# Three-block network with sparse attention and a chunked RWKV-style recurrence

A Trainium2 kernel in Tile, and a series of changes to it. Each change is traced through the code, then its result is given.

The kernel keeps activations transposed in [128, 256] tiles and multiplies them by weights split into a high and a low float32r part, summing the partial products in PSUM. Its blocks are Python generators that yield between steps, and helpers such as `run` and `weave` decide in which order their instructions are issued. In `rwkv`, masked gram matrices are formed per chunk of 128 tokens, a unit triangular matrix is inverted from 16×16 diagonal blocks upwards, and a loop over two chunks forms `R0`, `U`, the state `S0` and the normalised output `Y`. Working tiles share the 28 slots of tag `m2`, the 30 of tag `s` and the four PSUM slots of tag `pm`. Tile orders the engines by the tiles that they read and write, and frees a slot once every access of its tile is done.

## The inputs

The reference program's inputs, by name, type and shape:

~~~text
x: float32 [1, 256, 1024]
c: float32 [1, 1024]
ada_w: float32 [2, 1024, 3072]
ada_b: float32 [2, 3072]
norm_g: float32 [2, 1024]
even_in_w: float32 [1, 1024, 5120]
pool_w: float32 [1, 4, 256, 256]
pool_scale: float32 [1, 1024]
sgu_norm_g: float32 [1, 1024]
sgu_w: float32 [1, 8, 128, 128]
sgu_b: float32 [1, 8, 128]
even_out_w: float32 [1, 2048, 1024]
odd_in_w: float32 [1, 1024, 7184]
gla_gate_w: float32 [1, 16, 512]
gla_gate_b: float32 [1, 512]
gla_norm_g: float32 [1, 4, 256]
odd_out_w: float32 [1, 2048, 1024]
final_g: float32 [1024]
p_2: float32 [1, 1, 256, 256]
mix_pre_norm_2: float32 [1, 1024]
w_in_2: float32 [1, 1024, 6048]
rwkv_mu_2: float32 [1, 1696]
rwkv_w0_2: float32 [1, 512]
rwkv_w2_2: float32 [1, 32, 512]
rwkv_a0_2: float32 [1, 512]
rwkv_a2_2: float32 [1, 32, 512]
rwkv_g2_2: float32 [1, 96, 512]
rwkv_k_k_2: float32 [1, 512]
rwkv_k_a_2: float32 [1, 512]
rwkv_r_k_2: float32 [1, 8, 64]
rwkv_ln_w_2: float32 [1, 512]
rwkv_ln_b_2: float32 [1, 512]
w_attn_up_2: float32 [1, 256, 1024]
w_rwkv_up_2: float32 [1, 512, 1024]
w_out_2: float32 [1, 1024, 1024]
mix_post_norm_2: float32 [1, 1024]
ffn_pre_norm_2: float32 [1, 1024]
w_ff_in_2: float32 [1, 1024, 4096]
w_ff_out_2: float32 [1, 4096, 1024]
ffn_post_norm_2: float32 [1, 1024]
w_ple_2: float32 [1, 256, 1024]
w_ple_gate_2: float32 [1, 1024, 1024]
ple_post_norm_2: float32 [1, 1024]
~~~

## The kernel

This version passes the check below. Parts that the changes do not touch are left out, as marked.

~~~python
import math
from contextlib import ExitStack, contextmanager
import numpy as np
import concourse.bass as bass
import concourse.tile as tile
from concourse import mybir
from concourse._compat import with_exitstack
F32 = mybir.dt.float32
F32R = mybir.dt.float32r
I32 = mybir.dt.int32
AF = mybir.ActivationFunctionType
ALU = mybir.AluOpType
PSUM = bass.MemoryType.PSUM
P = 128
T = 256
D = 1024
NK = D // P
CHUNK = 1024
EPS = 1e-6
GN_EPS = 64e-5
DECAY_C = math.exp(-0.5)
PITCH = 16 * 512 + 16
VECS = [
    ("norm_g0", 8), ("norm_g1", 8), ("ada_b0", 24), ("ada_b1", 24),
    ("pool_scale", 8), ("sgu_g", 8), ("gate_b", 4), ("gla_g", 8), ("final_g", 8),
# ... lines 26 to 29 left out
VOFF = {}
# ... lines 31 to 34 left out
NVEC = _o
CONSTS = (
    [("ident", 128), ("ones", 128)],
    [("negones", 128), ("ntri", 128), ("glascan", 256), ("glamask", 512)],
    [("bd", 128), ("sel", 2), ("armask", 256), ("blk", 2), ("eye16", 256), ("attm", 768)],
    [("band", 4 * 272)],
)
COFF = {}
for _g, _l in enumerate(CONSTS):
    _o = 0
    for _n, _w in _l:
        COFF[_n] = (_g, _o, _w)
        _o += _w
NCONST = [sum(w for _, w in l) for l in CONSTS]
def _names(prefix, n):
    return [prefix + str(i) for i in range(n)]
CHUNKS = sum((_names(p, n) for p, n in [
    ("ada0_", 24), ("ada1_", 24), ("even_v", 8), ("even_a", 8), ("even_u", 8), ("pool", 2),
    ("even_g", 16), ("even_o", 16), ("sq", 8), ("sk", 8), ("sv", 8), ("gq", 4), ("gk", 4), ("gv", 8),
    ("odd_g", 16), ("odd_o", 16), ("rr", 4), ("rk", 4), ("rv", 4), ("aq", 6), ("ak", 6), ("av", 6),
    ("gate", 16), ("attn_up", 2), ("rwkv_up", 4), ("w_out", 8), ("ff_in", 32), ("ff_out", 32),
    ("ple", 2), ("ple_g", 8),
]), [])
CIDX = {n: i for i, n in enumerate(CHUNKS)}
def _consts():
    p = np.arange(P)[:, None]
    f = np.arange(P)[None, :]
    z = {}
    z["ident"] = (p == f)
    z["ones"] = np.ones((P, P))
    z["negones"] = -np.ones((P, P))
    z["ntri"] = -(p >= f).astype(np.float64)
    z["bd"] = (p // 64 == f // 64)
    z["sel"] = (p // 64 == np.arange(2)[None, :])
    z["armask"] = np.concatenate([p < f, p <= f], 1)
    z["blk"] = p % 32 // 16 == np.arange(2)[None, :]
    z["eye16"] = np.tile(np.eye(16).reshape(1, 256), (P, 1))
    z["glamask"] = np.tile((p % 64) <= np.arange(64)[None, :], (1, 8))
    def valid(t, s):
        d = t - s
        return [(d >= 0) & (d <= 128), (d >= 0) & (d % 4 == 0), (d >= 0) & (d % 16 == 0)]
    m1 = np.concatenate(valid(p + 128, np.arange(T)[None, :]), 1)
    z["attm"] = np.where(m1, 0.0, -1e30)
    inv = np.float32(10000.0) ** (-np.arange(0, 64, 2, dtype=np.float32) / np.float32(64))
    ang = np.arange(T, dtype=np.float32)[None, :] * inv.astype(np.float32)[np.arange(P) % 32][:, None]
    rope = np.concatenate([np.cos(ang), np.where(p % 64 < 32, -1.0, 1.0) * np.sin(ang)], 1)
    band = np.zeros((P, 4, 272))
    for g, w in enumerate((2, 4, 8, 16)):
        for a, t0, n, s0 in ((0, 0, 144, 0), (144, P, P, P)):
            d = t0 + np.arange(n)[None, :] - s0 - p
            count = np.minimum(t0 + np.arange(n) + 1, w)[None, :]
            band[:, g, a:a + n] = np.where((d >= 0) & (d < w), 1.0 / count, 0.0) - (d == 0)
    z["band"] = band.reshape(P, 4 * 272)
    z["glascan"] = np.tile((np.arange(T) % 64 != 0)[None, :], (P, 1))
    return [np.concatenate([np.asarray(z[n], np.float32).reshape(P, w) for n, w in l], 1)
            for l in CONSTS] + [rope.astype(np.float32)]
def _pack(inp):
    a = {k: np.asarray(v) for k, v in inp.items()}
    f32 = np.float32
    def col(v, w):
        v = v.reshape(-1)
        if v.size < w * P:
            v = np.concatenate([v, np.zeros(w * P - v.size, v.dtype)])
        return v.reshape(w, P).T
    mu = a["rwkv_mu_2"][0]
# ... lines 100 to 110 left out
    }
    vec = np.concatenate([col(vals[n], w) for n, w in VECS], 1)
    def rows(m, n):
        if m.shape[0] < n:
            m = np.concatenate([m, np.zeros((n - m.shape[0],) + m.shape[1:], m.dtype)])
        return m
    def kt(m):
        k = m.shape[0] // P
        return m.reshape(k, P, -1).transpose(1, 0, 2).reshape(P, -1)
    odd = a["odd_in_w"][0]
    win = a["w_in_2"][0]
    lora = np.concatenate([
        rows(np.concatenate([a["rwkv_w2_2"][0], a["rwkv_a2_2"][0]]), P),
        rows(a["rwkv_g2_2"][0], P),
    ], 1)
    mid = np.concatenate([kt(odd[:, 2048:2064]), kt(win[:, 3840:3904]), kt(win[:, 3904:4000])], 1)
    ch = {}
    def cols(name, m, n=P):
        for i in range(m.shape[1] // n):
            ch[name + str(i)] = kt(m[:, i * n:(i + 1) * n])
    def cols_k(name, m, n=P):
        r = CHUNK * P // n
        nb = m.shape[0] // r
        for i in range(m.shape[1] // n):
            for b in range(nb):
                ch[name + str(i * nb + b)] = kt(m[b * r:(b + 1) * r, i * n:(i + 1) * n])
# ... lines 137 to 155 left out
    cols("aq", win[:, 0:768])
    cols("ak", win[:, 768:1536])
    cols_k("av", win[:, 1536:2304], T)
    cols("rr", win[:, 2304:2816])
    cols("rk", win[:, 2816:3328])
    cols("rv", win[:, 3328:3840])
    cols("gate", win[:, 4000:6048])
# ... lines 163 to 169 left out
    cst = _consts()
    wall = np.empty((len(CHUNKS), P, CHUNK), f32)
    for n, i in CIDX.items():
        wall[i] = ch[n]
    return {
        "wall": wall,
        "xt": kt(a["x"][0].T),
        "pt": kt(a["p_2"][0, 0].T),
        "vec": vec,
        "c": a["c"],
# ... lines 180 to 189 left out
        "rope": cst[4],
    }
DBG = None
NY1, NY2, RA, RB, RC, RD = 6, 6, 10, 17, 27, 44
class Net:
    def __init__(self, ctx, tc, dram, out):
        self.tc, self.nc = tc, tc.nc
        self.d, self.out_d = dram, out
        self.cst = {}
        self.ctx = ctx
        pool = lambda n, b, **k: ctx.enter_context(tc.tile_pool(name=n, bufs=b, **k))
        self.kp = pool("kp", 1)
        self.wst = pool("wst", 4)
        self.wsp = pool("wsp", 3)
        self.s = pool("s", 30)
        self.hp = pool("hp", 10)
        self.ps = pool("ps", 4, space=PSUM)
        self.pm = pool("pm", 4, space=PSUM)
        self.dr = pool("dr", 1, space=bass.MemoryType.DRAM)
        self.uid = 0
        self.stage = "in"
        self.pinned = False
        self.last = {}
    def nm(self, s="t"):
        self.uid += 1
        return "%s_%s_%d" % (self.stage, s, self.uid)
    def v(self, name, i=0, n=1, p0=0, p1=P):
        o, w = VOFF[name]
        return self.vec[p0:p1, o + i:o + i + n]
    def k(self, name):
        g, o, w = COFF[name]
        return self.cst[g][:, o:o + w]
    def load_consts(self, g, pool):
        self.cst[g] = pool.tile([P, NCONST[g]], F32, name="cst%d" % g)
        (self.dma if g == 0 else self.nc.scalar.dma_start)(self.cst[g], self.d["cst%d" % g])
    def s1(self, name="s"):
        return self.s.tile([P, T], F32, tag="s", name=self.nm(name))
    def psum(self, n=512, name="ps"):
        return self.ps.tile([P, n], F32, tag="ps", name=self.nm(name))
    def pmisc(self, shape=(P, 512)):
        return self.pm.tile(list(shape), F32, tag="pm", name=self.nm("pm"))
    def m2(self, name="m", shape=(P, 512)):
        t = self.sp.tile([P, 512], F32, tag="m2", name=self.nm(name), bufs=28)
        return t if len(shape) == 2 else t.rearrange("p (a b) -> p a b", b=shape[-1])
    def b4(self, name="b", n=T):
        t = self.sp.tile([P, 1032], F32, tag="b4", name=self.nm(name), bufs=10)
        w = 1032 if n == P + 1 else 1024
        return t[:, 0:w].rearrange("p (a b) -> p a b", b=n)
    def tiny(self, n, dt=F32):
        return self.tp.tile([P, n], dt, tag="tiny%d" % n, name=self.nm("tn"))
    def mm(self, out, lhsT, rhs, start, stop):
        self.nc.tensor.matmul(out, lhsT, rhs, start=start, stop=stop)
    def o(self, ins):
        if self.pinned:
            self.tc.keep_in_program_order(ins)
        self.last[ins.ins.engine] = ins
    @contextmanager
    def behind(self):
        with ExitStack() as st:
            for ins in list(self.last.values()):
                st.enter_context(self.tc.issue_after(ins.ins))
            yield
    def dma(self, out, src):
        ins = self.nc.sync.dma_start(out, src)
        if self.pinned:
            self.tc.keep_in_program_order(ins)
    def tt(self, out, a, b, op=ALU.mult):
        self.o(self.nc.vector.tensor_tensor(out=out, in0=a, in1=b, op=op))
    def ts(self, out, a, s1, s2=None, op0=ALU.mult, op1=ALU.add):
        if s2 is None:
            self.o(self.nc.vector.tensor_scalar(out=out, in0=a, scalar1=s1, scalar2=None, op0=op0))
        else:
            self.o(self.nc.vector.tensor_scalar(out=out, in0=a, scalar1=s1, scalar2=s2, op0=op0, op1=op1))
    def stt(self, out, a, s, b, op0=ALU.mult, op1=ALU.mult):
        self.o(self.nc.vector.scalar_tensor_tensor(out=out, in0=a, scalar=s, in1=b, op0=op0, op1=op1))
    def act(self, out, a, func=AF.Copy, **k):
        self.o(self.nc.scalar.activation(out=out, in_=a, func=func, **k))
    def dbg(self, name, ap):
        if DBG is not None and name in DBG:
            self.nc.gpsimd.dma_start(DBG[name], ap)
    def load_mid(self, o, n):
        st = self.wst.tile([P, CHUNK], F32, tag="wst", name=self.nm("wst"))
        self.nc.sync.dma_start(st[:, 0:n], self.d["mid"][:, o:o + n])
        return st
    def load(self, name, pool=None):
        st = (pool or self.wst).tile([P, CHUNK], F32, tag="wst", name=self.nm("wst"))
        self.dma(st, self.d["wall"][CIDX[name]])
        return st
    def split_w(self, st, n=CHUNK, pool=None):
        hi = (pool or self.wsp).tile([P, CHUNK], F32R, tag="whi", name=self.nm("whi"))
        lo = (pool or self.wsp).tile([P, CHUNK], F32R, tag="wlo", name=self.nm("wlo"))
        self.act(hi[:, 0:n], st[:, 0:n])
        self.tt(lo[:, 0:n], st[:, 0:n], hi[:, 0:n].bitcast(F32), ALU.subtract)
        return hi, lo
    def weights(self, name, kt, pool=None):
        hi, lo = self.split_w(self.load(name), pool=pool)
        r = lambda t: t.rearrange("p (k n) -> p k n", k=kt)
        return r(hi), r(lo)
    def weights_mid(self, o, n):
        hi, lo = self.split_w(self.load_mid(o, NK * n), NK * n)
        return tuple(t[:, 0:NK * n].rearrange("p (k n) -> p k n", k=NK) for t in (hi, lo))
    def hl_tile(self, pool=None, tag="hl"):
        if pool == "m2":
            return self.sp.tile([P, 2, T], F32R, tag="m2", name=self.nm("mhl"), bufs=28)
        return (pool or self.hp).tile([P, 2, T], F32R, tag=tag, name=self.nm(tag))
    def split(self, src, pool=None, tag="hl"):
        t = self.hl_tile(pool, tag)
        self.act(t[:, 0, :], src)
        self.tt(t[:, 1, :], src, t[:, 0, :].bitcast(F32), ALU.subtract)
        return t
    def acc_T(self, acc, w, xs, m0, m1, k0=0, first=True, last=True):
        hi, lo = w
        n = len(xs)
        for k, x in enumerate(xs):
            wh, wl = hi[:, k0 + k, m0:m1], lo[:, k0 + k, m0:m1]
            self.mm(acc, wh, x[:, 0, :], first and k == 0, False)
            self.mm(acc, wh, x[:, 1, :], False, False)
            self.mm(acc, wl, x[:, 0, :], False, last and k == n - 1)
    def acc_tok(self, acc, w, xs, j, n0, n1, k0=0, first=True, last=True):
        hi, lo = w
        n = len(xs)
# ... lines 311 to 349 left out
    @staticmethod
    def run(*gens):
        for g in gens:
            for _ in g:
                pass
# ... lines 355 to 365 left out
    @staticmethod
    def weave(a, b, num, den):
        n = 0
        for _ in a:
            n += num
            while n >= den:
                next(b, None)
                n -= den
            yield
        for _ in b:
            yield
# ... lines 377 to 411 left out
    def all_sums(self, state):
        ps = self.pmisc((P, T))
        self.mm(ps, self.k("ones"), state[0], True, True)
        return ps
    def table(self, name):
        self.tc.keep_in_program_order(self.nc.scalar.preload_act_table_set(name))
# ... lines 418 to 435 left out
    def col_sums(self, state):
        ps = self.pmisc((P, 2))
        for j in range(2):
            self.mm(ps[:, j:j + 1], state[0][:, j * P:(j + 1) * P], self.k("ones")[:, 0:1], True, True)
        return ps
    def ada_row(self, l, part, k):
        w = self.load("ada%d_%d" % (l, 8 * part + k), self.ast)
        self.o(self.nc.vector.scalar_tensor_tensor(out=w, in0=w, scalar=0.5, in1=self.sc, op0=ALU.mult,
                                                   op1=ALU.mult, accum_out=self.ada[:, l, part, k:k + 1]))
    def ada_gen(self, l, parts):
        for part, k in parts:
            self.ada_row(l, part, k)
            yield
    def ada_gate(self, l):
        self.tt(self.ada[:, l, 2, :], self.ada[:, l, 2, :], self.v("ada_b%d" % l, 16, 8), ALU.add)
    def pools(self, *specs):
        st = ExitStack()
        out = [st.enter_context(self.tc.tile_pool(name=self.nm(n), bufs=b, reuse_waits="tile"))
               for n, b in specs]
        return st, out
    def build(self):
        nc, kp = self.nc, self.kp
        self.vec = kp.tile([P, NVEC], F32, name="vec")
        self.ada = kp.tile([P, 2, 3, 8], F32, name="ada")
        self.tp = self.ctx.enter_context(self.tc.tile_pool(name="tiny", bufs=6))
        ada_st, (ap,) = self.pools(("ap", 1))
        self.sc = ap.tile([P, D], F32, name="sc")
        self.b1 = kp.tile([P, 2, 8], F32, name="b1")
        self.eps = kp.tile([P, 1], F32, name="eps")
        nc.gpsimd.memset(self.eps, EPS)
        st, self.even_pools = self.pools(("sp", 1), ("yp", 16), ("pp", 6), ("pw", 1), ("ast", 5))
        self.even_st = st
        cb = self.even_pools[-1].tile([P, D], F32, tag="wst", name="cb")
        self.pinned = True
        nc.scalar.preload_act_table_set("silu_and_others")
        self.dma(cb, self.d["c"].partition_broadcast(P).rearrange("p a c -> p (a c)"))
        self.x = [self.s1("x") for _ in range(NK)]
        for k in range(NK):
            self.dma(self.x[k], self.d["xt"][:, k * T:(k + 1) * T])
        self.load_consts(0, kp)
        self.dma(self.vec, self.d["vec"])
        self.act(self.sc, cb, AF.Tanh, scale=0.5)
        self.table("natural_log_exp_and_others")
        state = []
        for k in range(NK):
            self.sq_add(state, self.x[k])
        self.stt(self.sc, self.sc, 1.0, cb, ALU.add, ALU.mult)
        self.rbc = self.rsqrt_all(self.all_sums(state))
        for l in range(2):
            self.ts(self.b1[:, l, :], self.v("ada_b%d" % l, 8, 8), 1.0, None, op0=ALU.add)
        self.even()
        self.odd()
        ada_st.close()
        self.block2()
    def mod_consts(self, l, k, dst):
        self.stt(dst[:, 0:1], self.ada[:, l, 1, k:k + 1], self.b1[:, l, k:k + 1], self.v("norm_g%d" % l, k),
                 ALU.add, ALU.mult)
        self.tt(dst[:, 1:2], self.ada[:, l, 0, k:k + 1], self.v("ada_b%d" % l, k), ALU.add)
        return dst[:, 0:1], dst[:, 1:2]
# ... lines 495 to 503 left out
    def even(self):
# ... lines 505 to 510 left out
        for f in range(NK):
# ... lines 512 to 518 left out
            hi, lo = (self.wsp.tile([P, 1, CHUNK], F32R, tag=n, name=self.nm(n)) for n in ("whi", "wlo"))
# ... lines 520 to 533 left out
        sbb = sp.tile([P, 8, P], F32, tag="sbb", name="sbb", bufs=1)
        nc.sync.dma_start(sbb, self.d["sgub"].partition_broadcast(P))
        wt = sp.tile([P, 8, P], F32, tag="wt", name="wt", bufs=1)
# ... lines 537 to 540 left out
        def spatial():
            ss = self.tiny(4)
            for i in range(4):
                junk = sp.tile([P, 512], F32, tag="junk", name=self.nm("junk"), bufs=1)
# ... lines 545 to 549 left out
            for i in range(4):
                t = sp.tile([P, 512], F32, tag="vh", name=self.nm("vh"), bufs=4)
# ... lines 552 to 568 left out
        def ev_a(g, j, acc):
            if j == 0:
                ap[g] = sp.tile([P, 2, T], F32, tag="ap", name=self.nm("ap"), bufs=3)
            self.act(ap[g][:, j, :], acc)
# ... lines 573 to 583 left out
        def pooled(g):
            for m in range(2):
                acc = self.psum(T)
                self.acc_T(acc, wpool[g], ph[g], m * P, (m + 1) * P, k0=2 * (g % 2))
                y = self.s1("ya")
                self.act(y, acc, AF.Copy, scale=self.v("pool_scale", 2 * g + m))
                ya.append(y)
        uz = []
        def ev_u(i, acc):
            self.tt(zs[i], acc, zs[i])
            uz.append(zs[i])
        ys = []
        def ev_g(i, acc):
            sil = self.s1("sil")
            self.act(sil, acc, AF.Silu)
            yy = self.s1("yy")
            self.tt(yy, (ya + uz)[i], sil)
            ys.append(self.split(yy, yp, "yhl"))
# ... lines 602 to 626 left out
        def ev_o(i, acc):
            t = self.s1("x1")
            self.stt(t, acc, self.ada[:, 0, 2, i:i + 1], self.x[i], ALU.mult, ALU.add)
            self.sq_add(state1, t)
            x1.append(t)
        ada = [(0, 2, k) for k in range(NK)] + [(1, part, k) for k in range(NK) for part in (1, 0)]
        def adas():
            for a in ada:
                self.ada_row(*a)
                yield
# ... lines 637 to 642 left out
    def odd(self):
# ... lines 644 to 649 left out
        self.gate_w = sp.tile([16, 512], F32, name="gate_w")
        nc.scalar.dma_start(self.gate_w, self.d["gate_w"])
        qs, ks, vs = [], [], {}
        def ev_q(i, acc):
            t = self.s1("sq")
            self.act(t, acc, AF.Copy, scale=128.0 ** -0.5)
            qs.append(t)
        def ev_k(i, acc):
            t = self.s1("sk")
            nc.vector.tensor_copy(t, acc)
            ks.append(t)
        def ev_v(i, j, acc):
            t = self.s1("sv")
            self.act(t, acc)
            vs[i, j] = t
        od, oc = [], []
        def heads(g):
            def one(h):
                yield from self.stick(qs[h], ks[h], [vs[g, j][:, (h % 2) * P:(h % 2 + 1) * P] for j in range(2)], od)
# ... lines 669 to 674 left out
        def proj(g):
            if g > 0:
                yield from self.gemm_T("sq", 2, hs, ev_q, first=2 * g)
            yield from self.gemm_T("sk", 2 if g else 1, hs, ev_k, first=2 * g if g else 1)
            yield from self.gemm_tok("sv", 1, hs, ev_v, first=g)
# ... lines 680 to 690 left out
        def ev_g(i, acc):
            sil = self.s1("sil")
            self.act(sil, acc, AF.Silu)
            yy = self.s1("yy")
            self.tt(yy, (oc + od)[i] if i < 8 else od[i - 8], sil)
            ys[i] = self.split(yy, yp, "yhl")
        self.table("silu_and_others")
        def gates():
            yield from self.gemm_T("odd_g", 8, hs, ev_g, first=8)
# ... lines 700 to 708 left out
        ug = kp_ug = self.kp.tile([P, 8], F32, name="ug")
# ... lines 710 to 737 left out
        self.rbc = self.kp.tile([P, T], F32, name="rbc_u")
# ... lines 739 to 744 left out
        self.r_u = self.kp.tile([P, 2], F32, name="r_u")
# ... lines 746 to 748 left out
    def stick(self, q, k, v, out):
        self.stage = "stick"
        sp, nc = self.sp, self.nc
        L = T + P
# ... lines 753 to 756 left out
        e = sp.tile([P, L], F32, tag="sb", name=self.nm("sbe"), bufs=6)
# ... lines 758 to 761 left out
        n = sp.tile([P, L], F32, tag="sb", name=self.nm("sbn"), bufs=6)
# ... lines 763 to 768 left out
        w = sp.tile([P, L], F32, tag="sb", name=self.nm("sbw"), bufs=6)
# ... lines 770 to 775 left out
        t = sp.tile([P, T], F32, tag="oo", name=self.nm("sbo"), bufs=16)
        nc.vector.tensor_copy(t, o)
        out.append(t)
        yield
    def strict(self, n):
        for a in (0, T):
            b = n[:, a:a + P]
            self.nc.gpsimd.affine_select(out=b, in_=b, pattern=[[1, P]], compare_op=ALU.is_gt, fill=0.0,
                                         base=0, channel_multiplier=-1)
    def gla_in(self, hs):
        self.stage = "gla"
        sp, nc = self.sp, self.nc
        NH = 4
        gq = sp.tile([P, NH, T], F32, tag="gq", name="gq", bufs=1)
        gk = sp.tile([P, NH, T], F32, tag="gk", name="gk", bufs=1)
        gv = [sp.tile([P, 1024], F32, tag="gv", name=self.nm("gv"), bufs=2) for _ in range(2)]
# ... lines 792 to 794 left out
        glr = sp.tile([16, T], F32, tag="glr", name="glr", bufs=1)
        nc.vector.tensor_copy(glr, acc[0:16, :])
        la = sp.tile([P, NH, T], F32, tag="la", name="la", bufs=1)
        e = sp.tile([P, NH, T], F32, tag="lae", name="lae", bufs=1)
        cum = sp.tile([P, NH, T], F32, tag="cum", name="cum", bufs=1)
# ... lines 800 to 827 left out
    def gla(self, out):
        sp, nc = self.sp, self.nc
        NH = 4
# ... lines 831 to 833 left out
        ket = [sp.tile([P, 512], F32, tag="ket", name=self.nm("ket"), bufs=2) for _ in range(2)]
# ... lines 835 to 845 left out
        att = sp.tile([P, 8, P], F32, tag="att", name="att", bufs=1)
# ... lines 847 to 853 left out
        for h in range(NH):
            S = {}
# ... lines 856 to 867 left out
            for u in range(2):
# ... lines 869 to 875 left out
                t = sp.tile([P, T], F32, tag="oo", name=self.nm("oc"), bufs=16)
# ... lines 877 to 896 left out
    def block2(self):
# ... lines 898 to 901 left out
        self.lora = sp.tile([P, 2, 512], F32, name="lora")
# ... lines 903 to 913 left out
        def ev_gate(i, acc):
            t = self.s1("gt")
            self.tt(t, acc, self.rbc)
            self.act(t, t, AF.Tanh, scale=0.5)
            gates[i] = t
# ... lines 919 to 943 left out
        def ev_m(i, acc):
            t = self.s1("mo")
            nc.vector.tensor_copy(t, acc)
            self.sq_add(state, acc)
            mo.append(t)
# ... lines 949 to 981 left out
        def sums():
            for k in range(NK):
                self.sq_add(state1, h1[k])
                yield
        self.run(self.weave(self.gemm_T("ff_in", 29, fs, ev_f, first=3), sums(), 1, 2))
        rf2 = sp.tile([P, T], F32, name="rf2")
        r = self.rsqrt_all(self.all_sums(state1))
        self.tt(rf2, r, r)
        rf4 = sp.tile([P, T], F32, name="rf4")
        self.tt(rf4, rf2, rf2)
        state2, fo = [], []
        def ev_fo(i, acc):
            t = self.s1("fo")
            nc.vector.tensor_copy(t, acc)
            self.sq_add(state2, acc)
            fo.append(t)
# ... lines 998 to 1008 left out
        post = sp.tile([P, D], F32, name="post")
        nc.scalar.dma_start(post, self.d["ple_post"].partition_broadcast(P).rearrange("p a c -> p (a c)"))
        ss = sp.tile([P, 2, 4], F32, name="ss")
        es = {}
        def ev_p(i, j, acc):
            t = self.s1("pth")
            self.act(t, acc, AF.Tanh, scale=0.5)
            e = pe[j][:, i * T:(i + 1) * T]
            self.stt(e, t, 1.0, e, ALU.add, ALU.mult)
            self.act(t, e, AF.Square, scale=0.5, accum_out=ss[:, j, i:i + 1])
            self.tt(e, e, post[:, i * T:(i + 1) * T])
# ... lines 1020 to 1038 left out
        h2t = [sp.tile([P, D], F32, name="h2t%d" % j) for j in range(2)]
# ... lines 1040 to 1059 left out
    def ple_in(self, fp):
        pt = fp.tile([P, 2, T], F32, tag="fhl", name="ptin")
        self.nc.sync.dma_start(pt, self.d["pt"].rearrange("p (k t) -> p k t", k=2))
        xs = [self.split(pt[:, k, :], fp, "fhl") for k in range(2)]
        pe = [self.sp.tile([P, D], F32, name="pe%d" % j) for j in range(2)]
# ... lines 1065 to 1081 left out
    def rwkv_in(self, us, out):
        sp, nc = self.sp, self.nc
        o, n = VOFF["mu_r"][0], 14
        rest = self.kp.tile([P, n], F32, name="mu_rest")
        self.ts(rest, self.vec[:, o:o + n], -1.0, 1.0)
        def shifted(z, name, i, dst, n):
            d = self.s1("shd")
            j = VOFF[name][0] + i - o
            self.act(d[0:n], z[0:n, 1:T + 1], AF.Copy, scale=rest[0:n, j:j + 1])
            self.stt(dst, z[0:n, 0:T], self.v(name, i, p1=n), d[0:n], ALU.mult, ALU.add)
        def padded(acc, n):
            z = self.m2("shz")
            nc.gpsimd.memset(z[:, 0:1], 0.0)
            self.tt(z[0:n, 1:T + 1], acc, self.rbc[0:n, :])
            return z
# ... lines 1097 to 1104 left out
            def ev(i, acc, nme=nme, dst=dst):
                shifted(padded(acc, P), "mu_" + nme, i, dst[:, i, :], P)
# ... lines 1107 to 1112 left out
    def rwkv_prep(self, x):
# ... lines 1114 to 1118 left out
        half = self.kp.tile([P, 16], F32, name="half")
# ... lines 1120 to 1138 left out
        L = self.b4("L", P + 1)
# ... lines 1140 to 1161 left out
        exf = kq.rearrange("p i t -> p (i t)")
        nc.vector.tensor_copy(exf.rearrange("p (a b) -> p a b", b=64), rn.unsqueeze(2).to_broadcast([P, 16, 64]))
        yield
        kk = self.b4("kk")
        for i in range(4):
            ps = self.pmisc((P, T))
            for c in range(2):
                nc.tensor.transpose(ps[:, c * P:(c + 1) * P], exf[:, c * 512 + i * P:c * 512 + (i + 1) * P], ident)
            self.stt(kk[:, i, :], k[:, i, :], self.v("k_k", i), ps)
        bv = self.b4("bv")
        for i in range(4):
            f = self.s1("fk")
            self.ts(f, ta[:, i, :], half[:, 8 + i:9 + i], half[:, 12 + i:13 + i])
            self.tt(k[:, i, :], k[:, i, :], f)
            self.stt(f, r[:, i, :], self.v("r_k", i), k[:, i, :])
            ps = self.pmisc((P, T))
            self.mm(ps, self.k("bd"), f, True, True)
            self.tt(bv[:, i, :], ps, v[:, i, :])
            yield
        R = self.b4("R")
# ... lines 1182 to 1184 left out
        B = ta
# ... lines 1186 to 1188 left out
        A = kk
        self.tt(c8(A), c8(kk), Ep[:, :, 0:P])
        K = k
# ... lines 1192 to 1195 left out
        def to_tok(src, c):
            ps = self.pmisc()
            for i in range(4):
                nc.tensor.transpose(ps[:, i * P:(i + 1) * P], src[:, i, c * P:(c + 1) * P], ident)
            t = self.m2("tok")
            self.act(t, ps)
            return t
        V = [to_tok(v, c) for c in range(2)]
# ... lines 1204 to 1206 left out
    def rwkv(self, x, outs):
        sp, nc = self.sp, self.nc
        A, R, B, K, V, Bt, Kt, bv, g, fac = x["prep"]
        ident = self.k("ident")
        self.stage = "rwlev"
        bcast = lambda m: m.unsqueeze(1).to_broadcast([P, 4, P])
        strict = bcast(self.k("armask")[:, 0:P])
        causal = bcast(self.k("armask")[:, P:2 * P])
        def gram(X, Y, c, hh, mask):
            q, cs = slice(64 * hh, 64 * hh + 64), slice(c * P, (c + 1) * P)
            ps = self.pmisc((P, 4, P))
            for i in range(4):
                self.mm(ps[:, i, :], X[q, i, cs], Y[q, i, cs], True, True)
            t = self.m2("G", (P, 4, P))
            self.tt(t, ps, mask)
            return t
        groups = [(c, hh) for c in range(2) for hh in range(2)]
        G, TT = {}, [self.b4("TT", P) for _ in range(2)]
        for t in TT:
            nc.gpsimd.memset(t, 0.0)
        gd = self.dr.tile([4, 8 * PITCH], F32, name="gd")
        td = self.dr.tile([32, 16, 64], F32, name="td")
        bl = self.sp.tile([P, 16, 16], F32, name="bl")
        for n, gr in enumerate(groups):
            G[gr] = gram(B, A, *gr, strict)
            nc.sync.dma_start(gd[n, 0:P * 512].rearrange("(p x) -> p x", x=512), G[gr].rearrange("p a b -> p (a b)"))
            yield
        src = gd.rearrange("n (b x) -> (n b) x", x=PITCH)[:, 0:16 * 512].rearrange("b (r i c) -> b r i c", i=4, c=P)
        for i in range(4):
            nc.sync.dma_start(bl[32 * i:32 * i + 32], src[:, :, i, 0:16])
        def others():
            for c in range(2):
                for name, X, Y, mask in (("ak", K, A, strict), ("rb", B, R, causal), ("rk", K, R, causal)):
                    for hh in range(2):
                        pre[name, c, hh] = gram(X, Y, c, hh, mask)
                        yield
        pre = {}
        og = others()
        for _ in range(NY1):
            next(og, None)
            yield
        for t in range(1, 15):
            w = self.sp.tile([P, 56], F32, tag="fs", name=self.nm("fs"), bufs=2)
            w = w[:, 0:t * (15 - t)].rearrange("p (a b) -> p a b", a=t)
            shape = [P, t, 15 - t]
            self.tt(w, bl[:, 0:t, t:t + 1].to_broadcast(shape), bl[:, t:t + 1, t + 1:16].to_broadcast(shape))
            self.tt(bl[:, 0:t, t + 1:16], bl[:, 0:t, t + 1:16], w, ALU.add)
        self.tt(bl, bl, self.k("eye16").rearrange("p (a b) -> p a b", a=16), ALU.add)
        for i in range(4):
            nc.sync.dma_start(td[:, :, 16 * i:16 * i + 16], bl[32 * i:32 * i + 32])
        yield
        tb = self.s1("tb").rearrange("p (g x) -> p g x", g=4)
        nc.sync.dma_start(tb, td.rearrange("(g b) r x -> (b r) g x", g=4))
        for _ in range(NY2):
            next(og, None)
            yield
        self.run(og)
        yield from self.weave(self.inverse(0, G, tb, TT[0]), self.inverse(1, G, tb, TT[1]), 1, 1)
        self.stage = "rwch"
        S0 = None
        ys = []
        heads = [(h, h // 2, h % 2, slice(64 * h, 64 * h + 64), slice(64 * (h % 2), 64 * (h % 2) + 64))
                 for h in range(8)]
        for c in range(2):
            cs = slice(c * P, (c + 1) * P)
            ak, rb, rk = ([pre[n, c, hh] for hh in range(2)] for n in ("ak", "rb", "rk"))
            ps = self.pmisc()
            for h, i, hh, hs, q in heads:
                if c and hh == 0:
                    self.mm(ps[:, i * P:(i + 1) * P], A[:, i, cs], S0[:, i, :], True, False)
                self.mm(ps[:, hs], ak[hh][:, i, :], V[c][:, hs], c == 0, c == 0 or hh == 1)
            R0 = self.m2("R0")
            self.act(R0, ps)
            yield
            ps = self.pmisc()
            for h, i, hh, hs, q in heads:
                self.mm(ps[:, hs], TT[c][:, 4 * hh + i, :], R0[:, hs], True, True)
            U = self.m2("U")
            self.act(U, ps)
            yield
            if c == 0:
                pst = self.pmisc((P, 4, 64))
                for h, i, hh, hs, q in heads:
                    self.mm(pst[q, i, :], Bt[:, hs], U[:, hs], True, False)
                    self.mm(pst[q, i, :], Kt[:, hs], V[0][:, hs], False, True)
                S0 = self.m2("S0", (P, 4, P))
                nc.gpsimd.memset(S0, 0.0)
                for q in (0, 64):
                    qs = slice(q, q + 64)
                    self.tt(S0[qs, :, qs], pst[qs], fac[qs].unsqueeze(2).to_broadcast([64, 4, 64]))
            ps = self.pmisc()
            for h, i, hh, hs, q in heads:
                if c and hh == 0:
                    self.mm(ps[:, i * P:(i + 1) * P], R[:, i, cs], S0[:, i, :], True, False)
                self.mm(ps[:, hs], rb[hh][:, i, :], U[:, hs], c == 0, False)
                self.mm(ps[:, hs], rk[hh][:, i, :], V[c][:, hs], False, c == 0 or hh == 1)
            yield
            Y = self.m2("Y", (P, 8, 64))
            self.act(Y.rearrange("p h d -> p (h d)"), ps)
            mu = self.tiny(8)
            nc.vector.reduce_sum(out=mu, in_=Y, axis=mybir.AxisListType.X)
            self.ts(mu, mu, 1.0 / 64)
            self.tt(Y, Y, mu.unsqueeze(2).to_broadcast([P, 8, 64]), ALU.subtract)
            sq = self.m2("Ysq", (P, 8, 64))
            self.act(sq, Y, AF.Square)
            va = self.tiny(8)
            nc.vector.reduce_sum(out=va, in_=sq, axis=mybir.AxisListType.X)
            rs = self.rsqrt(va, 8, 1.0 / 64, GN_EPS)
            self.tt(Y, Y, rs.unsqueeze(2).to_broadcast([P, 8, 64]))
            ys.append(Y.rearrange("p h d -> p (h d)"))
            yield
        for i in range(4):
            ps = self.pmisc((P, T))
            for c in range(2):
                nc.tensor.transpose(ps[:, c * P:(c + 1) * P], ys[c][:, i * P:(i + 1) * P], ident)
            t = sp.tile([P, T], F32, tag="ot", name=self.nm("orw"), bufs=2)
            self.act(t, ps, AF.Identity, scale=self.v("ln_w", i), bias=self.v("ln_b", i))
# ... lines 1324 to 1327 left out
            self.dbg("orw_%d" % i, t)
            outs.append(self.split(t, "m2"))
            yield
    def inverse(self, c, G, tb, full):
        nc = self.nc
        M = [(4 * hh + i, G[c, hh][:, i, :]) for i in range(4) for hh in range(2)]
        half = self.k("blk")
        tile_ = lambda n, w: self.s1(n)[:, 0:8 * w].rearrange("p (m c) -> p m c", m=8)
        q = lambda b, n=32: slice(b, b + n)
        tt, tn = tile_("tt", 32), tile_("tn", 32)
        self.tt(tt.rearrange("p m (a c) -> p m a c", a=2),
                tb[:, 2 * c:2 * c + 2, :].rearrange("p g (i c) -> p (g i) c", c=16).unsqueeze(2).to_broadcast([P, 8, 2, 16]),
                half.unsqueeze(1).unsqueeze(3).to_broadcast([P, 8, 2, 16]))
        flat = lambda t: t.rearrange("p m c -> p (m c)")
        nc.vector.transpose(flat(tn), flat(tt))
        yield
        ps = self.pmisc((P, 8, 16))
        for m, g in M:
            for b in range(0, P, 32):
                self.mm(ps[q(b), m, :], g[q(b), q(b)], tn[q(b), m, 0:16], True, True)
        p1 = tile_("P1", 16)
        self.act(p1, ps, AF.Copy, scale=half[:, 1:2])
        yield
        ps = self.pmisc((P, 8, 16))
        for m, g in M:
            for b in range(0, P, 32):
                self.mm(ps[q(b), m, :], tt[q(b), m, :], p1[q(b), m, :], True, True)
        self.tt(tn[:, :, 0:16], tn[:, :, 0:16], ps, ALU.add)
        tt = tile_("tt", 32)
        nc.vector.transpose(flat(tt), flat(tn))
        yield
        ps = self.pmisc((P, 8, 32))
        for m, g in M:
            for b in (0, 64):
                self.mm(ps[q(b + 32), m, :], g[q(b), q(b + 32)], tn[q(b), m, :], True, True)
        p1 = tile_("P1", 32)
        self.act(p1[q(32)], ps[q(32)])
        nc.vector.tensor_copy(p1[q(96)], ps[q(96)])
        for b in range(0, P, 32):
            self.act(full[q(b), :, q(b)], tt[q(b)])
        low = self.m2("low", (P, 8, 64))
        nc.gpsimd.memset(low[q(0), :, 32:64], 0.0)
        for b in (0, 32):
            self.act(low[q(b), :, q(b)], tn[q(b)])
        yield
        ps = self.pmisc((P, 8, 32))
        for m, g in M:
            self.mm(ps[q(32), m, :], tt[q(32), m, :], p1[q(32), m, :], True, True)
            for b in (0, 64):
                self.mm(ps[q(b), m, :], p1[q(b + 32), m, :], tt[q(b + 32), m, :], True, True)
        nc.vector.tensor_copy(low[q(32), :, 0:32], ps[q(32)])
        for b in (0, 64):
            self.act(full[q(b), :, q(b + 32)], ps[q(b)])
        yield
        ps = self.pmisc((P, 8, 64))
        for m, g in M:
            self.mm(ps[64:P, m, :], g[0:64, 64:P], low[0:64, m, :], True, True)
        p1 = self.m2("P1", (P, 8, 64))
        self.act(p1[64:P], ps[64:P])
        yield
        ps = self.pmisc((P, 8, 64))
        for m, g in M:
            self.mm(ps[0:64, m, :], p1[64:P, m, :], full[64:P, m, 64:P], True, True)
        nc.vector.tensor_copy(full[0:64, :, 64:P], ps[0:64])
        yield
    def attention_in(self, us, out):
        self.stage = "att"
        sp, nc = self.sp, self.nc
        ident = self.k("ident")
        cr = self.s1("cosr")
        sr = self.s1("sinr")
        nc.scalar.dma_start(cr, self.d["rope"][:, 0:T])
        nc.scalar.dma_start(sr, self.d["rope"][:, T:2 * T])
        self.tt(cr, cr, self.rbc)
        self.tt(sr, sr, self.rbc)
        rot = {}
        def rope(pre):
            raw = {}
            def ev(i, acc):
                if i % 2 == 0:
                    raw[i // 2] = self.m2("raw", (P, 2, T))
                t = raw[i // 2]
                self.act(t[:, i % 2, :], acc)
                if i % 2:
                    sw = self.m2("swp", (P, 2, T))
                    for a in range(4):
                        b = a ^ 1
                        nc.gpsimd.dma_start(sw[32 * a:32 * a + 32], t[32 * b:32 * b + 32])
                    o = self.m2("rot", (P, 2, T))
                    bc = lambda m: m.unsqueeze(1).to_broadcast([P, 2, T])
                    self.tt(o, t, bc(cr))
                    self.tt(sw, sw, bc(sr))
                    self.tt(o, o, sw, ALU.add)
                    rot[pre, i // 2] = o
            yield from self.gemm_T(pre, 6, us, ev)
        yield from rope("aq")
        yield from rope("ak")
        va = [self.b4("va").rearrange("p a b -> p (a b)")[:, 0:768] for _ in range(2)]
        yield from self.gemm_tok("av", 3, us,
                                 lambda i, j, a: self.act(va[j][:, i * T:(i + 1) * T], a, AF.Copy,
                                                          scale=self.r_u[:, j:j + 1]))
        out["qkv"] = rot, va
    def attention(self, x, outs):
        sp, nc = self.sp, self.nc
        rot, va = x["qkv"]
        ident = self.k("ident")
        osb = []
        for j in range(2):
            n = P * (j + 1)
            o_ps = self.pmisc((P, T))
            rden = self.kp.tile([P, 4], F32, name=self.nm("rden"))
            for h in range(4):
                q = slice(64 * (h % 2), 64 * (h % 2) + 64)
                s = self.b4("sc").rearrange("p a b -> p (a b)")[:, 0:3 * n]
                mx = self.tiny(3)
                for g in range(3):
                    ps = self.pmisc((P, n))
                    self.mm(ps, rot["aq", g][q, h // 2, j * P:(j + 1) * P], rot["ak", g][q, h // 2, 0:n], True, True)
                    nc.vector.tensor_tensor_reduce(
                        out=s[:, g * n:(g + 1) * n], in0=ps, in1=self.k("attm")[:, g * T + T - n:(g + 1) * T],
                        scale=1.0, scalar=-3e38, op0=ALU.add, op1=ALU.max, accum_out=mx[:, g:g + 1])
                nb = self.tiny(1)
                nc.vector.reduce_max(out=nb, in_=mx, axis=mybir.AxisListType.X)
                self.ts(nb, nb, -0.125)
                den = self.tiny(1)
                self.act(s, s, AF.Exp, scale=0.125, bias=nb, accum_out=den)
                nc.vector.reciprocal(rden[:, h:h + 1], den)
                yield
                nblk = 3 * (j + 1)
                pts = []
                for b0 in range(0, nblk, 4):
                    nb_ = min(4, nblk - b0)
                    ps = self.pmisc((P, 4, P))
                    for b in range(nb_):
                        nc.tensor.transpose(ps[:, b, :], s[:, (b0 + b) * P:(b0 + b + 1) * P], ident)
                    pt = self.m2("aPT", (P, 4, P))
                    self.act(pt[:, 0:nb_, :], ps[:, 0:nb_, :])
                    pts += [pt[:, b, :] for b in range(nb_)]
                for b in range(nblk):
                    g, sb = b // (j + 1), b % (j + 1)
                    self.mm(o_ps[:, 64 * h:64 * h + 64], pts[b], va[sb][:, (g * 4 + h) * 64:(g * 4 + h + 1) * 64],
                            b == 0, b == nblk - 1)
                yield
            o = sp.tile([P, T], F32, tag="ao", name=self.nm("ao"), bufs=2).rearrange("p (h d) -> p h d", h=4)
            self.tt(o, o_ps.rearrange("p (h d) -> p h d", h=4), rden.unsqueeze(2).to_broadcast([P, 4, 64]))
            osb.append(o.rearrange("p h d -> p (h d)"))
        for i in range(2):
            ps = self.pmisc((P, T))
            for j in range(2):
                nc.tensor.transpose(ps[:, j * P:(j + 1) * P], osb[j][:, i * P:(i + 1) * P], ident)
            t = sp.tile([P, T], F32, tag="ot", name=self.nm("aoT"), bufs=2)
            self.act(t, ps)
            self.dbg("oat_%d" % i, t)
            outs.append(self.split(t, "m2"))
        yield
@with_exitstack
def kernel_body(ctx: ExitStack, tc: tile.TileContext, *args):
    Net(ctx, tc, dict(zip(_INS, args)), args[-1]).build()
_INS = ["wall", "xt", "pt", "vec", "c", "ple_post", "gate_w", "lora", "mid", "sguw", "sgub", "cst0", "cst1", "cst2", "cst3", "rope"]
def kernel(**inputs):
    import concourse.bacc as _bacc
    import concourse.tile as _tile
    from concourse.bass_utils import run_bass_kernel_spmd as _run
    packed = _pack(inputs)
    nc = _bacc.Bacc("TRN2", target_bir_lowering=False, num_devices=1)
    arrays, args = {}, []
    for name in _INS:
        a = np.ascontiguousarray(packed[name])
        arrays[f"in_{name}_dram"] = a
        args.append(nc.dram_tensor(f"in_{name}_dram", a.shape, mybir.dt.from_np(a.dtype), kind="ExternalInput").ap())
    args.append(nc.dram_tensor("out_0_dram", (T, D), F32, kind="ExternalOutput").ap())
# ... lines 1499 to 1503 left out
~~~

## The check

Each version is built for the chip and then run in the instruction-level simulator with its race detector on. The run must end, and the outputs must be finite and agree with the reference within bounds. A version can fail by a data race (a PSUM bank conflict among them), a semaphore race, a deadlock, NaN or inf, wrong values, a read of memory that it has not written, or a refusal by the build. The simulator fills memory that was never written with NaN and refuses most reads of bytes that still belong to an earlier tile. Tile gives a tile its slot at its first write; tiles of one tag take their slots in the order in which the code first writes them, while other ready work may be reordered; a deadlock over slots is found when the kernel is built.

## Change 1, to the kernel above

~~~diff
--- before.py
+++ after.py
@@ -190,7 +190,7 @@
         "rope": cst[4],
     }
 DBG = None
-NY1, NY2, RA, RB, RC, RD = 6, 6, 10, 17, 27, 44
+NY1, NY2, RA, RB, RC, RD = 6, 6, 10, 17, 27, 80
 class Net:
     def __init__(self, ctx, tc, dram, out):
         self.tc, self.nc = tc, tc.nc
@@ -1234,16 +1234,7 @@
         src = gd.rearrange("n (b x) -> (n b) x", x=PITCH)[:, 0:16 * 512].rearrange("b (r i c) -> b r i c", i=4, c=P)
         for i in range(4):
             nc.sync.dma_start(bl[32 * i:32 * i + 32], src[:, :, i, 0:16])
-        def others():
-            for c in range(2):
-                for name, X, Y, mask in (("ak", K, A, strict), ("rb", B, R, causal), ("rk", K, R, causal)):
-                    for hh in range(2):
-                        pre[name, c, hh] = gram(X, Y, c, hh, mask)
-                        yield
-        pre = {}
-        og = others()
         for _ in range(NY1):
-            next(og, None)
             yield
         for t in range(1, 15):
             w = self.sp.tile([P, 56], F32, tag="fs", name=self.nm("fs"), bufs=2)
@@ -1258,9 +1249,7 @@
         tb = self.s1("tb").rearrange("p (g x) -> p g x", g=4)
         nc.sync.dma_start(tb, td.rearrange("(g b) r x -> (b r) g x", g=4))
         for _ in range(NY2):
-            next(og, None)
-            yield
-        self.run(og)
+            yield
         yield from self.weave(self.inverse(0, G, tb, TT[0]), self.inverse(1, G, tb, TT[1]), 1, 1)
         self.stage = "rwch"
         S0 = None
@@ -1269,7 +1258,10 @@
                  for h in range(8)]
         for c in range(2):
             cs = slice(c * P, (c + 1) * P)
-            ak, rb, rk = ([pre[n, c, hh] for hh in range(2)] for n in ("ak", "rb", "rk"))
+            ak = [gram(K, A, c, hh, strict) for hh in range(2)]
+            rb = [gram(B, R, c, hh, causal) for hh in range(2)]
+            rk = [gram(K, R, c, hh, causal) for hh in range(2)]
+            yield
             ps = self.pmisc()
             for h, i, hh, hs, q in heads:
                 if c and hh == 0:
@@ -1284,6 +1276,12 @@
             U = self.m2("U")
             self.act(U, ps)
             yield
+            ps = self.pmisc()
+            for h, i, hh, hs, q in heads:
+                if c and hh == 0:
+                    self.mm(ps[:, i * P:(i + 1) * P], R[:, i, cs], S0[:, i, :], True, False)
+                self.mm(ps[:, hs], rb[hh][:, i, :], U[:, hs], c == 0, False)
+                self.mm(ps[:, hs], rk[hh][:, i, :], V[c][:, hs], False, c == 0 or hh == 1)
             if c == 0:
                 pst = self.pmisc((P, 4, 64))
                 for h, i, hh, hs, q in heads:
@@ -1294,12 +1292,6 @@
                 for q in (0, 64):
                     qs = slice(q, q + 64)
                     self.tt(S0[qs, :, qs], pst[qs], fac[qs].unsqueeze(2).to_broadcast([64, 4, 64]))
-            ps = self.pmisc()
-            for h, i, hh, hs, q in heads:
-                if c and hh == 0:
-                    self.mm(ps[:, i * P:(i + 1) * P], R[:, i, cs], S0[:, i, :], True, False)
-                self.mm(ps[:, hs], rb[hh][:, i, :], U[:, hs], c == 0, False)
-                self.mm(ps[:, hs], rk[hh][:, i, :], V[c][:, hs], False, c == 0 or hh == 1)
             yield
             Y = self.m2("Y", (P, 8, 64))
             self.act(Y.rearrange("p h d -> p (h d)"), ps)
~~~

The change forms the `ak`, `rb` and `rk` grams inside the chunk loop instead of ahead of it in `others`, issues the output matmuls into `ps` before the `S0` update, and raises `RD` to 80. Two things are to be checked: whether the second chunk's output matmuls read an `S0` already written, and whether the later gram tiles find `m2` and `pm` slots without a circular wait.

`S0` is written only under `if c == 0:`, by a `memset` and two `self.tt` calls. The matmuls that read `S0[:, i, :]` stand under `if c and hh == 0:`, so only trip c = 1 issues them, one trip after those writes, and Tile makes them wait for the writers. In trip 0 the moved block reads only `U`, `V` and the grams. The update uses the name `pst`, so `ps` still names the output sum at the copy into `Y`.

Each gram takes one `pm` tile, read last by its own `self.tt(t, ps, mask)`. In trip 0 `ps` and `pst` are held together; `o_ps` of `attention` makes three of four, and `pst` is read before the next `yield`. For `m2`, a trip's six grams are last read in that trip. With `R0`, `U`, `S0`, two `Y` and `Ysq` that is 12. `V`, `Bt` and `Kt` add 4, `rot` 6 and `aPT` 2: 24 of 28. Each slot waited for is freed by an earlier line.

Verdict: it passes the check.

Result: the version passed the check.

## Change 2, on top of change 1

This one passes the check and is taken as given; a later change starts from it.

~~~diff
--- before.py
+++ after.py
@@ -19,6 +19,7 @@
 EPS = 1e-6
 GN_EPS = 64e-5
 DECAY_C = math.exp(-0.5)
+LEVELS = (16, 32, 64)
 PITCH = 16 * 512 + 16
 VECS = [
     ("norm_g0", 8), ("norm_g1", 8), ("ada_b0", 24), ("ada_b1", 24),
@@ -36,7 +37,7 @@
 CONSTS = (
     [("ident", 128), ("ones", 128)],
     [("negones", 128), ("ntri", 128), ("glascan", 256), ("glamask", 512)],
-    [("bd", 128), ("sel", 2), ("armask", 256), ("blk", 2), ("eye16", 256), ("attm", 768)],
+    [("bd", 128), ("sel", 2), ("armask", 256), ("blk", 8), ("eye16", 256), ("lev", 128 * len(LEVELS)), ("attm", 768)],
     [("band", 4 * 272)],
 )
 COFF = {}
@@ -67,8 +68,10 @@
     z["bd"] = (p // 64 == f // 64)
     z["sel"] = (p // 64 == np.arange(2)[None, :])
     z["armask"] = np.concatenate([p < f, p <= f], 1)
-    z["blk"] = p % 32 // 16 == np.arange(2)[None, :]
+    z["blk"] = p // 16 == np.arange(8)[None, :]
     z["eye16"] = np.tile(np.eye(16).reshape(1, 256), (P, 1))
+    z["lev"] = np.concatenate(
+        [(p // (2 * b) == f // (2 * b)) & (p % (2 * b) >= b) & (f % (2 * b) < b) for b in LEVELS], 1)
     z["glamask"] = np.tile((p % 64) <= np.arange(64)[None, :], (1, 8))
     def valid(t, s):
         d = t - s
@@ -1221,9 +1224,8 @@
             self.tt(t, ps, mask)
             return t
         groups = [(c, hh) for c in range(2) for hh in range(2)]
-        G, TT = {}, [self.b4("TT", P) for _ in range(2)]
-        for t in TT:
-            nc.gpsimd.memset(t, 0.0)
+        lev = self.k("lev").rearrange("p (l n) -> p l n", l=len(LEVELS))
+        G, TT, TN = {}, {}, {}
         gd = self.dr.tile([4, 8 * PITCH], F32, name="gd")
         td = self.dr.tile([32, 16, 64], F32, name="td")
         bl = self.sp.tile([P, 16, 16], F32, name="bl")
@@ -1246,11 +1248,46 @@
         for i in range(4):
             nc.sync.dma_start(td[:, :, 16 * i:16 * i + 16], bl[32 * i:32 * i + 32])
         yield
-        tb = self.s1("tb").rearrange("p (g x) -> p g x", g=4)
+        tb = self.m2("tb", (P, 4, P))[:, :, 0:64]
         nc.sync.dma_start(tb, td.rearrange("(g b) r x -> (b r) g x", g=4))
         for _ in range(NY2):
             yield
-        yield from self.weave(self.inverse(0, G, tb, TT[0]), self.inverse(1, G, tb, TT[1]), 1, 1)
+        for n, gr in enumerate(groups):
+            TT[gr] = self.m2("TT", (P, 4, P))
+            shape = [P, 4, 8, 16]
+            self.tt(TT[gr].rearrange("p i (b c) -> p i b c", c=16),
+                    tb[:, n, :].rearrange("p (i c) -> p i c", c=16).unsqueeze(2).to_broadcast(shape),
+                    self.k("blk").unsqueeze(1).unsqueeze(3).to_broadcast(shape))
+            ps = self.pmisc((P, 4, P))
+            for i in range(4):
+                nc.tensor.transpose(ps[:, i, :], TT[gr][:, i, :], ident)
+            TN[gr] = self.m2("TN", (P, 4, P))
+            self.act(TN[gr], ps)
+            yield
+        for l in range(len(LEVELS)):
+            last = l == len(LEVELS) - 1
+            p1s = {}
+            for gr in groups:
+                ps = self.pmisc((P, 4, P))
+                for i in range(4):
+                    self.mm(ps[:, i, :], G[gr][:, i, :], TN[gr][:, i, :], True, True)
+                p1s[gr] = self.m2("P1", (P, 4, P))
+                self.tt(p1s[gr], ps, bcast(lev[:, l, :]))
+                yield
+            for gr in groups:
+                p1 = p1s[gr]
+                pn = self.pmisc((P, 4, P))
+                if not last:
+                    for i in range(4):
+                        self.mm(pn[:, i, :], TT[gr][:, i, :], p1[:, i, :], True, True)
+                    self.tt(TN[gr], TN[gr], pn, ALU.add)
+                    pt = self.pmisc((P, 4, P))
+                else:
+                    pt = pn
+                for i in range(4):
+                    self.mm(pt[:, i, :], p1[:, i, :], TT[gr][:, i, :], True, True)
+                self.tt(TT[gr], TT[gr], pt, ALU.add)
+                yield
         self.stage = "rwch"
         S0 = None
         ys = []
@@ -1272,7 +1309,7 @@
             yield
             ps = self.pmisc()
             for h, i, hh, hs, q in heads:
-                self.mm(ps[:, hs], TT[c][:, 4 * hh + i, :], R0[:, hs], True, True)
+                self.mm(ps[:, hs], TT[c, hh][:, i, :], R0[:, hs], True, True)
             U = self.m2("U")
             self.act(U, ps)
             yield
@@ -1292,6 +1329,12 @@
                 for q in (0, 64):
                     qs = slice(q, q + 64)
                     self.tt(S0[qs, :, qs], pst[qs], fac[qs].unsqueeze(2).to_broadcast([64, 4, 64]))
+            ps = self.pmisc()
+            for h, i, hh, hs, q in heads:
+                if c and hh == 0:
+                    self.mm(ps[:, i * P:(i + 1) * P], R[:, i, cs], S0[:, i, :], True, False)
+                self.mm(ps[:, hs], rb[hh][:, i, :], U[:, hs], c == 0, False)
+                self.mm(ps[:, hs], rk[hh][:, i, :], V[c][:, hs], False, c == 0 or hh == 1)
             yield
             Y = self.m2("Y", (P, 8, 64))
             self.act(Y.rearrange("p h d -> p (h d)"), ps)
~~~

## Change 3, on top of change 1

~~~diff
--- before.py
+++ after.py
@@ -1367,7 +1367,8 @@
             self.mm(ps[q(32), m, :], tt[q(32), m, :], p1[q(32), m, :], True, True)
             for b in (0, 64):
                 self.mm(ps[q(b), m, :], p1[q(b + 32), m, :], tt[q(b + 32), m, :], True, True)
-        nc.vector.tensor_copy(low[q(32), :, 0:32], ps[q(32)])
+        off = tile_("off", 32)
+        nc.vector.tensor_copy(off[q(32)], ps[q(32)])
         for b in (0, 64):
             self.act(full[q(b), :, q(b + 32)], ps[q(b)])
         yield
~~~

The change copies the result in `ps[q(32)]` to a new tile `off` instead of to `low[q(32), :, 0:32]`. Two things are to be checked: whether `off` gets a slot of tag `s` without a circular wait, and whether every element of `low[0:64]` that the matmul into `ps[64:P]` reads has been written.

`tile_("off", 32)` takes one of the 30 slots of tag `s`. Its only access is the `tensor_copy` that writes it, so its slot is free again once that copy ends. In the same inverse, the last reads of `tn`, of the second `tt` and of the 32-wide `p1` all stand before that copy. No line reads `off`, so a later tile in its slot waits for that copy alone, and it closes no circle.

`low` is an `m2` tile viewed as [128, 8, 64]. Its writes are the `memset` of `low[q(0), :, 32:64]` and the `act` into `low[q(b), :, q(b)]` for b = 0 and 32. They cover partitions 0 to 31 in full, and partitions 32 to 63 in columns 32 to 63 only.

The next step issues `self.mm(ps[64:P, m, :], g[0:64, 64:P], low[0:64, m, :], True, True)` for all eight `m`. It reads partitions 32 to 63, columns 0 to 31, which no line writes; those bytes belong to the slot's earlier tile. On a chip stale numbers would enter the product in place of an inverse block.

Verdict: it reads memory that it has not written, or goes out of bounds.

Result: the version read memory that it had not written, or went out of bounds.

~~~text
RuntimeError: Attempt to read data for sbuf tensor rwlev_low_1349_7353 (id: 1104) accessed memory that's potentially conflicting with
  - att_swp_1153_6217 (line 232, id: 961)
~~~

## Change 4, on top of change 2

~~~diff
--- before.py
+++ after.py
@@ -1236,7 +1236,16 @@
         src = gd.rearrange("n (b x) -> (n b) x", x=PITCH)[:, 0:16 * 512].rearrange("b (r i c) -> b r i c", i=4, c=P)
         for i in range(4):
             nc.sync.dma_start(bl[32 * i:32 * i + 32], src[:, :, i, 0:16])
+        def others():
+            for c in range(2):
+                for name, X, Y, mask in (("ak", K, A, strict), ("rb", B, R, causal), ("rk", K, R, causal)):
+                    for hh in range(2):
+                        pre[name, c, hh] = gram(X, Y, c, hh, mask)
+                        yield
+        pre = {}
+        og = others()
         for _ in range(NY1):
+            next(og, None)
             yield
         for t in range(1, 15):
             w = self.sp.tile([P, 56], F32, tag="fs", name=self.nm("fs"), bufs=2)
@@ -1329,12 +1338,6 @@
                 for q in (0, 64):
                     qs = slice(q, q + 64)
                     self.tt(S0[qs, :, qs], pst[qs], fac[qs].unsqueeze(2).to_broadcast([64, 4, 64]))
-            ps = self.pmisc()
-            for h, i, hh, hs, q in heads:
-                if c and hh == 0:
-                    self.mm(ps[:, i * P:(i + 1) * P], R[:, i, cs], S0[:, i, :], True, False)
-                self.mm(ps[:, hs], rb[hh][:, i, :], U[:, hs], c == 0, False)
-                self.mm(ps[:, hs], rk[hh][:, i, :], V[c][:, hs], False, c == 0 or hh == 1)
             yield
             Y = self.m2("Y", (P, 8, 64))
             self.act(Y.rearrange("p h d -> p (h d)"), ps)
@@ -1363,68 +1366,6 @@
             self.dbg("orw_%d" % i, t)
             outs.append(self.split(t, "m2"))
             yield
-    def inverse(self, c, G, tb, full):
-        nc = self.nc
-        M = [(4 * hh + i, G[c, hh][:, i, :]) for i in range(4) for hh in range(2)]
-        half = self.k("blk")
-        tile_ = lambda n, w: self.s1(n)[:, 0:8 * w].rearrange("p (m c) -> p m c", m=8)
-        q = lambda b, n=32: slice(b, b + n)
-        tt, tn = tile_("tt", 32), tile_("tn", 32)
-        self.tt(tt.rearrange("p m (a c) -> p m a c", a=2),
-                tb[:, 2 * c:2 * c + 2, :].rearrange("p g (i c) -> p (g i) c", c=16).unsqueeze(2).to_broadcast([P, 8, 2, 16]),
-                half.unsqueeze(1).unsqueeze(3).to_broadcast([P, 8, 2, 16]))
-        flat = lambda t: t.rearrange("p m c -> p (m c)")
-        nc.vector.transpose(flat(tn), flat(tt))
-        yield
-        ps = self.pmisc((P, 8, 16))
-        for m, g in M:
-            for b in range(0, P, 32):
-                self.mm(ps[q(b), m, :], g[q(b), q(b)], tn[q(b), m, 0:16], True, True)
-        p1 = tile_("P1", 16)
-        self.act(p1, ps, AF.Copy, scale=half[:, 1:2])
-        yield
-        ps = self.pmisc((P, 8, 16))
-        for m, g in M:
-            for b in range(0, P, 32):
-                self.mm(ps[q(b), m, :], tt[q(b), m, :], p1[q(b), m, :], True, True)
-        self.tt(tn[:, :, 0:16], tn[:, :, 0:16], ps, ALU.add)
-        tt = tile_("tt", 32)
-        nc.vector.transpose(flat(tt), flat(tn))
-        yield
-        ps = self.pmisc((P, 8, 32))
-        for m, g in M:
-            for b in (0, 64):
-                self.mm(ps[q(b + 32), m, :], g[q(b), q(b + 32)], tn[q(b), m, :], True, True)
-        p1 = tile_("P1", 32)
-        self.act(p1[q(32)], ps[q(32)])
-        nc.vector.tensor_copy(p1[q(96)], ps[q(96)])
-        for b in range(0, P, 32):
-            self.act(full[q(b), :, q(b)], tt[q(b)])
-        low = self.m2("low", (P, 8, 64))
-        nc.gpsimd.memset(low[q(0), :, 32:64], 0.0)
-        for b in (0, 32):
-            self.act(low[q(b), :, q(b)], tn[q(b)])
-        yield
-        ps = self.pmisc((P, 8, 32))
-        for m, g in M:
-            self.mm(ps[q(32), m, :], tt[q(32), m, :], p1[q(32), m, :], True, True)
-            for b in (0, 64):
-                self.mm(ps[q(b), m, :], p1[q(b + 32), m, :], tt[q(b + 32), m, :], True, True)
-        nc.vector.tensor_copy(low[q(32), :, 0:32], ps[q(32)])
-        for b in (0, 64):
-            self.act(full[q(b), :, q(b + 32)], ps[q(b)])
-        yield
-        ps = self.pmisc((P, 8, 64))
-        for m, g in M:
-            self.mm(ps[64:P, m, :], g[0:64, 64:P], low[0:64, m, :], True, True)
-        p1 = self.m2("P1", (P, 8, 64))
-        self.act(p1[64:P], ps[64:P])
-        yield
-        ps = self.pmisc((P, 8, 64))
-        for m, g in M:
-            self.mm(ps[0:64, m, :], p1[64:P, m, :], full[64:P, m, 64:P], True, True)
-        nc.vector.tensor_copy(full[0:64, :, 64:P], ps[0:64])
-        yield
     def attention_in(self, us, out):
         self.stage = "att"
         sp, nc = self.sp, self.nc
~~~

The change runs `others` for `NY1` steps, storing gram tiles in `pre`, and deletes the output matmuls after the `S0` update and the method `inverse`. Two things are to be checked: whether the added gram tiles obtain and release `m2` and `pm` slots without blocking later tiles, and whether the `ps` copied into `Y` holds its chunk's full output sum.

`NY1` is 6, so `others` is advanced six times and forms the six grams of c = 0. Each takes one `pm` tile, which `self.tt(t, ps, mask)` reads, and one `m2` tile, which that same `tt` writes. The chunk loop builds `ak`, `rb` and `rk` by calling `gram` itself, so no instruction reads a tile in `pre`. Holding the Python object in the dictionary adds no access, and the slot is free after the `tt`. Even if all six were still held at the end of the `NY1` steps, with `G` 4, `V`, `Bt` and `Kt` 4, `rot` 6 and `aPT` 2 they would be 22 of 28.

The version it starts from issues the output matmuls twice, before and after the `S0` update. The earlier block stays, and `pst` does not rebind its `ps`. Trip 0 sums `rb` with `U` and `rk` with `V`; trip 1 adds `R` with the `S0` that trip 0 wrote. `Y` copies that full sum. The level steps use `TT` and `TN`, so the deleted `inverse` is not called by `rwkv`.

Verdict: it passes the check.

Result: the version passed the check.
